# YOCO trunk: gated linear attention, differential attention and two FFN blocks

A Trainium2 kernel in Tile, and a series of changes to it. Each change is traced through the code, then its result is given.

The kernel runs 256 tokens through gated linear attention, an FFN, differential attention and a second FFN. Weights follow one fixed stream: `load` brings 1024-column raws from DRAM on the sync queue, `convert` splits each into an F32R `hi` and a remainder `lo` on ScalarE and VectorE, and `take` hands the pair to the matmuls. In `mm_act` and `triple` each product is three matmuls into PSUM, and some pairs of weight chunks use a seven-product scheme over summed weights and prepared activation `Forms`, recombined by `early` and `late`. `pump` bounds how far conversion runs ahead by `n_free + NRING` and `n_take + cap`, and `defer` with `tick` places normalisation and transposes between matmuls. Semaphores and slots are generated from tracked reads and writes of tiles.

## The inputs

The reference program's inputs, by name, type and shape:

~~~text
x: float32 [1, 256, 2048]
rel_bias_table: float32 [32, 8]
kv_norm_g: float32 [2048]
w_kv: float32 [2048, 4096]
gla_w_in: float32 [1, 2048, 6160]
gla_w_fgate: float32 [1, 16, 1024]
gla_b_fgate: float32 [1, 1024]
gla_norm_g: float32 [1, 512]
gla_w_out: float32 [1, 2048, 2048]
diff_w_q: float32 [1, 2048, 2048]
diff_lam_q1: float32 [1, 128]
diff_lam_k1: float32 [1, 128]
diff_lam_q2: float32 [1, 128]
diff_lam_k2: float32 [1, 128]
diff_subln_g: float32 [1, 256]
diff_w_out: float32 [1, 2048, 2048]
pre_mix_g: float32 [2, 2048]
post_mix_g: float32 [2, 2048]
pre_ffn_g: float32 [2, 2048]
post_ffn_g: float32 [2, 2048]
ffn_w_gate_up: float32 [2, 2048, 11264]
ffn_w_down: float32 [2, 5632, 2048]
~~~

## The kernel

This version passes the check below. Parts that the changes do not touch are left out, as marked.

~~~python
import math
from contextlib import ExitStack
import numpy as np
import concourse.bass as bass
import concourse.tile as tile
from concourse import mybir
from concourse._compat import with_exitstack
from concourse.masks import make_identity
F32 = mybir.dt.float32
F32R = mybir.dt.float32r
U8 = mybir.dt.uint8
AF = mybir.ActivationFunctionType
ALU = mybir.AluOpType
AX = mybir.AxisListType
P = 128
D = 2048
SEQ = 256
KT = D // P
C = 512
D_FF = 5632
GLA_HEADS = 4
GLA_DK = 1024
GATE_RANK = 16
RANKS = 3 * GATE_RANK
GATE_TAU = 16.0
CHUNK = 64
DIFF_HEADS = 8
DIFF_HD = 128
REL_BUCKETS = 32
REL_MAX_EXACT = 16
REL_MAX_DIST = 128
EPS = 1e-6
NEG = -1.0e30
LAMBDA_INIT = 0.8 - 0.6 * math.exp(-0.3 * 1)
FF_GROUPS = ((0, 1), (2, 3), (4, 5), (6, 7), (8,), (9, 10))
FAST_MIX = (0, 2, 4, 6)
FAST_FFN = (0, 2, 3, 4, 6)
FAST_SECOND = (0, 2, 4, 6)
FAST_OUT = (0, 2, 3, 5)
FAST_V = (0, 2, 4, 5)
SKEW, LAST_SKEW = 7, 8
CHAIN = (3, 4, 5, 6)
FIRST_X = {1: [(1, 0), (0, 1)], 3: [(1, 1)], 5: [(0, 2)], 7: [(1, 2)], 9: [(0, 3)], 11: [(1, 3)]}
NRAW, NRING = 5, 9
V_BEGIN, V_EVERY, V_Q = 16, 3, 1
def ffn_pairs(c):
    return FAST_SECOND if c == 1 else FAST_FFN
def ffn_steps():
    steps, waiting = [], []
    for grp in FF_GROUPS:
        for n, c in enumerate(grp):
            steps.append(("up", c))
            if waiting and (n or len(grp) > 1):
                steps.append(waiting.pop(0))
        if len(grp) == 1:
            steps.append(waiting.pop(0))
            waiting.append(("down", grp, (0, 1, 2, 3)))
        else:
            steps.append(("down", grp, (0, 1)))
            waiting.append(("down", grp, (2, 3)))
    return steps + waiting
def down_order(grp, chunks):
    if len(grp) == 2 and chunks == (0, 1):
        return [(c, half + s) for half in (0, 2) for c in chunks for s in range(2)]
    return [(c, s) for c in chunks for s in range(2 * len(grp))]
def weight_stream():
    out = []
    def chunk(name, n, ns=8, s0=0):
        out.extend((name, (n, s0 + s), "plain") for s in range(ns))
    def block(name, n):
        out.extend((name, (n, s), "plain") for s in range(2))
    def duo(c1, c2, fast):
        for s in range(8):
            if s in fast:
# ... lines 75 to 77 left out
    def ffn(i):
        for kind, which, *chunks in ffn_steps():
            if kind == "down":
                out.extend((f"w_d{i}", (c, 2 * which[0] + s), "plain") for c, s in down_order(which, *chunks))
            elif which == 0:
                chunk(f"w_gu{i}", 0)
                chunk(f"w_gu{i}", 11)
            else:
                duo((f"w_gu{i}", which), (f"w_gu{i}", 11 + which), ffn_pairs(which))
# ... lines 87 to 93 left out
    for h in range(1, GLA_HEADS):
        duo(("gla_w_v", h), ("gla_w_r", h), FAST_MIX)
    def middle_duo(name, fast):
        chunk(name, 0)
        duo((name, 1), (name, 2), fast)
        chunk(name, 3)
# ... lines 100 to 109 left out
    return out
def load_list(stream):
    out = []
    for name, idx, kind in stream:
        if kind in ("plain", "beside"):
            out.append((name, idx))
        elif kind == "a":
            out.extend((name, (n, idx[2])) for name, n in idx[:2])
    return out
class Split:
    def __init__(self, tiles):
        self.tiles = tiles
    def part(self, kt, n, sl, which):
        tile, k = self.tiles[kt // 8], kt % 8
        return tile[:, k : k + n, which, sl]
    def hi(self, kt, sl=slice(None)):
        return self.part(kt, 1, sl, 0)[:, 0, :]
    def lo(self, kt, sl=slice(None)):
        return self.part(kt, 1, sl, 1)[:, 0, :]
    def tokens(self, kt, b):
        sl = slice(b * P, (b + 1) * P)
        return self.hi(kt, sl), self.lo(kt, sl)
    def both(self, kt):
        return self.tiles[kt // 8][:, kt % 8, :, :].rearrange("p w t -> p (w t)")
class Forms:
    def __init__(self, pairs, always, tile):
        self.pairs, self.tiles, self.d = pairs, [tile], None
        self.plain = [k for k in range(KT) if k // 2 not in always]
    def all(self, i, p):
        return self.tiles[i // 4][:, i % 4, p, :, :]
    def fast(self, i, which):
        return tuple(self.all(i, p)[:, which, :] for p in range(2))
    def diff(self, kt):
        return tuple(self.d[:, self.plain.index(kt), p, :] for p in range(2))
class Trunk:
    def __init__(self, ctx, tc, t):
        self.ctx, self.tc, self.nc, self.t = ctx, tc, tc.nc, t
        def pool(name, **kw):
            return ctx.enter_context(tc.tile_pool(name=name, bufs=1, **kw))
# ... lines 149 to 154 left out
        self.n = 0
        self.later = []
        self.stream = weight_stream()
        self.loads = load_list(self.stream)
        self.n_used = self.n_done = 0
        self.subs = {}
        self.raws = {}
        self.n_dma = self.n_conv = self.n_take = self.n_free = 0
        self.pool_lo = set()
        self.n_narrow = 0
        self.cap = 2
        self.ident = self.const.tile([P, P], F32, tag="ident", name="ident")
    def uid(self, s):
        self.n += 1
        return f"{s}_{self.n}"
    def acc(self):
        return self.psum.tile([P, C], F32, tag="acc", name=self.uid("acc"), bufs=6)
    def tp(self):
        return self.psum.tile([P, 4, P], F32, tag="tp", name=self.uid("tp"), bufs=2)
    def scratch(self):
        return self.hs.tile([P, C], F32, tag="hs", name=self.uid("hs"), bufs=3)
    def stat(self, w=4):
        return self.const.tile([P, w], F32, tag=f"stat{w}", name=self.uid("st"), bufs=8)
    def keep(self, name, w=1):
        return self.const.tile([P, w], F32, tag=name, name=name)
    def whole(self, i, shape, name, dt=F32):
        return self.big.tile(shape, dt, tag=f"big{i}", name=name)
    def pair(self, i, what):
        return Split([self.whole(2 * i + j, [P, KT // 2, 2, SEQ], f"{what}_{j}", F32R) for j in range(2)])
    def urgent(self, fn):
        def run(*a):
            with self.tc.high_priority():
                fn(*a)
        return run
    def defer(self, ticks, fn):
        self.later.append([ticks, fn])
    def tick(self):
        for e in self.later:
            e[0] -= 1
        due = [e for e in self.later if e[0] <= 0]
        self.later = [e for e in self.later if e[0] > 0]
        for e in due:
            e[1]()
    def load(self):
        name, idx = self.loads[self.n_dma]
        raw = self.ring.tile([P, 1024], F32, tag="raw", name=self.uid("raw"), bufs=NRAW)
        self.nc.sync.dma_start(raw, self.t[name][idx])
        self.raws[self.n_dma] = raw
        self.n_dma += 1
    def raw(self):
        if self.n_dma == self.n_used:
            self.load()
        self.n_used += 1
        return self.raws.pop(self.n_used - 1)
    def places(self, w):
        if w == 1024:
            return [self.ring.tile([P, w], F32R, tag=n, name=self.uid(n), bufs=NRING) for n in ("hi", "lo")]
        pool, bufs, rooms = self.narrow
        turn = self.n_narrow % (bufs + rooms)
        self.n_narrow += 1
        if turn >= bufs:
            return self.room[turn - bufs]
        return [pool.tile([P, w], F32R, tag=n + "5", name=self.uid(n), bufs=bufs) for n in ("hi", "lo")]
    def split_halves(self, src):
        nc = self.nc
        hi, lo = self.places(2 * C)
        for j in range(2):
            sl = slice(j * C, (j + 1) * C)
            nc.vector.tensor_copy(hi[:, sl], src[:, sl])
            nc.vector.tensor_tensor(out=lo[:, sl], in0=src[:, sl], in1=hi[:, sl].bitcast(F32), op=ALU.subtract)
        return hi, lo
    def split(self, src, gp=False):
        nc = self.nc
        w = src.shape[-1]
        hi, lo = self.places(w)
        nc.scalar.copy(hi, src)
        eng = nc.gpsimd if gp else nc.vector
        eng.tensor_tensor(out=lo, in0=src, in1=hi.bitcast(F32), op=ALU.subtract)
        return hi, lo
    def split_beside(self, src):
        hi = self.places(1024)[0]
        self.nc.scalar.copy(hi, src)
        h, v = (a[:, : KT * RANKS].rearrange("p (k r) -> p k r", k=KT) for a in (hi, src))
        self.nc.vector.tensor_tensor(
            out=h[:, :, 2 * GATE_RANK :], in0=v[:, :, 2 * GATE_RANK :], in1=h[:, :, :GATE_RANK].bitcast(F32),
            op=ALU.subtract,
        )
        return hi
    def sums(self):
        nc = self.nc
        r1, r2 = self.pending
        t2 = self.narrow[0].tile([P, C], F32, tag="sum", name=self.uid("sum"))
        def add(out, in0, in1):
            nc.vector.tensor_tensor(out=out, in0=in0, in1=in1, op=ALU.add)
        add(r1[:, :C], r1[:, :C], r2[:, :C])
        add(r2[:, :C], r2[:, :C], r2[:, C:])
        add(t2, r1[:, :C], r2[:, C:])
        add(r1[:, C:], t2, r1[:, C:])
        self.pending = r1, r2, t2
    def convert(self):
        n = self.n_conv
        kind = self.stream[n][2]
        self.n_done += kind in ("plain", "beside", "c", "b")
        if kind == "plain":
            self.subs[n] = self.split(self.raw(), n in self.pool_lo) if n else self.split_halves(self.raw())
        elif kind == "beside":
            self.subs[n] = self.split_beside(self.raw())
        elif kind == "a":
            self.pending = self.raw(), self.raw()
            self.subs[n] = self.split(self.pending[0])
        else:
            if kind == "b":
                self.sums()
            self.subs[n] = self.split(self.pending["cbd".index(kind)])
        self.n_conv += 1
    def pump(self):
        n = len(self.stream)
        while self.n_conv < min(n, self.n_free + NRING, self.n_take + self.cap):
            self.convert()
            while self.n_dma < min(len(self.loads), self.n_done + NRAW):
                self.load()
    def take(self, name, idx, kind="plain"):
        n = self.n_take
        assert self.stream[n] == (name, idx, kind), (self.stream[n], name, idx, kind)
        self.n_take += 1
        self.pump()
        return self.subs.pop(n)
    def free(self):
        self.n_free += 1
        self.cap += self.n_free >= 8
        self.pump()
    def mm_act(self, ps, aT, b, s, wp, ns):
        nc = self.nc
        whi, wlo = wp
        for j in range(2):
            kt = 2 * s + j
            ah = aT.hi(kt, slice(b * P, (b + 1) * P))
            al = aT.lo(kt, slice(b * P, (b + 1) * P))
            rh = whi[:, j * C : (j + 1) * C]
            rl = wlo[:, j * C : (j + 1) * C]
            nc.tensor.matmul(ps, ah, rh, start=(kt == 0), stop=False)
            nc.tensor.matmul(ps, ah, rl, start=False, stop=False)
            nc.tensor.matmul(ps, al, rh, start=False, stop=(kt == 2 * ns - 1))
    def chunk_act(self, aT, w, n, ns, evac, s0=0, head=0, tail=0, hook=None):
        ps = [self.acc(), self.acc()]
        subs = {}
        for s in range(head):
            subs[s] = self.take(w, (n, s0 + s))
            self.mm_act(ps[0], aT, 0, s, subs[s], ns)
            if hook:
                hook(s, 0)
            self.tick()
        for s in range(head):
            self.mm_act(ps[1], aT, 1, s, subs[s], ns)
            if hook:
                hook(s, 1)
            self.free()
            self.tick()
        for s in range(head, ns - tail):
            wp = self.take(w, (n, s0 + s))
            for b in range(2):
                self.mm_act(ps[b], aT, b, s, wp, ns)
                if s == ns - 1:
                    evac(b, ps[b])
                if hook:
                    hook(s, b)
                if b:
                    self.free()
                self.tick()
        if not tail:
            return
        for s in range(ns - tail, ns):
            subs[s] = self.take(w, (n, s0 + s))
            self.mm_act(ps[0], aT, 0, s, subs[s], ns)
            self.tick()
        evac(0, ps[0])
        for s in range(ns - tail, ns):
            self.mm_act(ps[1], aT, 1, s, subs[s], ns)
            self.free()
            self.tick()
        evac(1, ps[1])
    def down_act(self, aT, w, s0, order, ns, evac, skew=0):
        ps, taken = {}, {}
        def run(u, b):
            c, s = order[u]
            if c not in ps:
                ps[c] = [self.acc(), self.acc()]
            if not b:
                taken[u] = self.take(w, (c, s0 + s))
            self.mm_act(ps[c][b], aT, b, s, taken[u], ns)
            if s == ns - 1:
                evac(c, b, ps[c][b])
            if b:
                self.free()
            self.tick()
        n = len(order) - skew
        for u in range(n):
            run(u, 0)
            run(u, 1)
        for b in range(2):
            for u in range(n, len(order)):
                run(u, b)
    def triple(self, ps, a, w, j, first, last):
        nc = self.nc
        ah, al = a
        wh, wl = (t[:, j * C : (j + 1) * C] for t in w)
        nc.tensor.matmul(ps, ah, wh, start=first, stop=False)
        nc.tensor.matmul(ps, ah, wl, start=False, stop=False)
        nc.tensor.matmul(ps, al, wh, start=False, stop=last)
    def duo_act(self, aT, forms, fast, c1, c2, early, late):
        ps = [self.acc() for _ in range(6)] + [self.tp().rearrange("p j t -> p (j t)")]
        for s in range(8):
            k1, k2 = 2 * s, 2 * s + 1
            if s in fast:
# ... lines 369 to 376 left out
                for kind, prods in plan.items():
                    wp = self.take("duo", (c1, c2, s), kind)
                    for j, (bank, (i, which)) in enumerate(prods):
                        plain = kind == "a" or bank == 3
                        a = aT.tokens(i, which) if plain else forms.fast(i, which)
                        stop = last and bank in (0, 5, 6)
                        self.triple(ps[bank], a, wp, j, first, stop)
                    self.free()
                    if kind != "d":
                        self.tick()
                if last:
                    early(ps)
                continue
            for (w, n), pair in ((c1, ((1, 0), (3, 1))), (c2, ((4, 1), (2, 2)))):
                wp = self.take(w, (n, s))
                for bank, which in pair:
                    for j in range(2):
                        a = forms.diff(k1 + j) if which == 2 else aT.tokens(k1 + j, which)
                        self.triple(ps[bank], a, wp, j, False, s == 7 and j == 1)
                    if s == 7:
                        late(bank, ps)
                    if bank in (2, 3):
                        self.free()
                    self.tick()
    def duo_apart(self, aT, forms, fast, chunks, early, late):
        ps = {}
        def add(bank, a, wp, j, last):
            first = bank not in ps
            if first:
                ps[bank] = self.acc() if bank < 6 else self.tp().rearrange("p j t -> p (j t)")
            self.triple(ps[bank], a, wp, j, first, last)
        for s in range(8):
            k1, k2 = 2 * s, 2 * s + 1
            if s not in fast:
                for (w, n), banks in zip(chunks, ((1, 3), (2, 7))):
                    wp = self.take(w, (n, s))
                    for b, bank in enumerate(banks):
                        for j in range(2):
                            add(bank, aT.tokens(k1 + j, b), wp, j, s == 7 and j == 1)
                        if b:
                            self.free()
                        if s == 7:
                            late(bank, ps)
                        self.tick()
                continue
            f, last = forms.pairs.index(s), s == fast[-1]
            plan = {
                "a": ((0, aT.tokens(k1, 0)), (1, aT.tokens(k2, 0))),
                "b": ((6, forms.fast(f, 2)), (2, forms.fast(f, 3))),
                "c": ((4, forms.fast(f, 0)), (3, aT.tokens(k2, 1))),
                "d": ((5, forms.fast(f, 1)),),
            }
            for kind, prods in plan.items():
                wp = self.take("duo", (*chunks, s), kind)
                for j, (bank, a) in enumerate(prods):
                    add(bank, a, wp, j, last and bank in (0, 4, 5, 6))
                self.free()
                if kind != "d":
                    self.tick()
            if last:
                early(ps)
    def rest_of(self, forms, i, name):
        rest = self.whole(i, [P, KT, 2, P], name, F32R)
        m = 4 * max(len(forms.pairs) - 4, 0)
        if m:
            forms.tiles.append(rest[:, :m, :, :].rearrange("p (f w) h t -> p f h w t", w=4))
        n = m + len(forms.plain)
        forms.d = rest[:, m:n, :, :]
        rooms = self.narrow[2]
        room = rest[:, n : n + 4 * rooms, :, :].rearrange("p (r w) h t -> p r (w h t)", w=2)
        self.room = [(room[:, 2 * i, :], room[:, 2 * i + 1, :]) for i in range(rooms)]
    def build_forms(self, aT, forms, rooms):
        nc = self.nc
        def op(out, in0, in1, how):
            nc.vector.tensor_tensor(out=out, in0=in0, in1=in1, op=how)
        def split(dst, src):
            hi, lo = dst
            nc.scalar.copy(hi, src)
            op(lo, src, hi.bitcast(F32), ALU.subtract)
# ... lines 456 to 477 left out
        return fasts, diffs
    def block_w(self, aT, w, n, evac):
        nc = self.nc
        ps = self.acc()
# ... lines 482 to 495 left out
    def summed(self, out, p=P):
        def evac(ps):
            half = self.scratch()[:p, :SEQ]
            self.nc.scalar.copy(half, ps[:p, SEQ:])
            self.nc.vector.tensor_tensor(out=out, in0=ps[:p, :SEQ], in1=half, op=ALU.add)
        return evac
    def split_T(self, dst, kt0, src, b):
        nc = self.nc
        tp = self.tp()
        for j in range(4):
            nc.tensor.transpose(tp[:, j, :], src[:, j * P : (j + 1) * P], self.ident)
        hi, lo = (dst.part(kt0, 4, slice(b * P, (b + 1) * P), i) for i in range(2))
        nc.scalar.copy(hi, tp)
        nc.vector.tensor_tensor(out=lo, in0=tp, in1=hi.bitcast(F32), op=ALU.subtract)
    def rstd(self, ss, n, w, out=None):
        nc = self.nc
        st = self.stat()
# ... lines 513 to 525 left out
    def square(self, src, acc):
        junk = self.hs.tile([P, C], F32, tag="junk", name=self.uid("junk"), bufs=1)
        self.nc.scalar.activation(junk[:, : src.shape[-1]], src, AF.Square, accum_out=acc)
    def gain(self, vec, c):
        g = self.hs.tile([P, C], F32, tag="gain", name=self.uid("gain"), bufs=2)
        self.nc.sync.dma_start(g, vec[:, c * C : (c + 1) * C].partition_broadcast(P))
        return g
    def scaled_T(self, dst, b, c, xc, gi, plain=None):
        nc = self.nc
        tp = self.tp()
        for j in range(4):
            nc.tensor.transpose(tp[:, j, :], xc[:, j * P : (j + 1) * P], self.ident)
        hi, lo = (dst.part(4 * c, 4, slice(b * P, (b + 1) * P), i) for i in range(2))
        g = [self.gcols[:, gi * KT + 4 * c + j : gi * KT + 4 * c + j + 1] for j in range(4)]
        for j in range(4):
            nc.scalar.activation(hi[:, j, :], tp[:, j, :], AF.Copy, scale=g[j])
        for j in range(4):
            nc.vector.scalar_tensor_tensor(
                out=lo[:, j, :], in0=tp[:, j, :], scalar=g[j], in1=hi[:, j, :].bitcast(F32),
                op0=ALU.mult, op1=ALU.subtract,
            )
        if plain is not None:
            nc.scalar.copy(plain[:, 4 * c : 4 * c + 4, b * P : (b + 1) * P], tp)
    def scaled(self, dst, kt, xt, gi):
        nc = self.nc
        hi, lo = dst.hi(kt), dst.lo(kt)
        g = self.gcols[:, gi * KT + kt : gi * KT + kt + 1]
        nc.scalar.activation(hi, xt, AF.Copy, scale=g)
        nc.vector.scalar_tensor_tensor(
            out=lo, in0=xt, scalar=g, in1=hi.bitcast(F32), op0=ALU.mult, op1=ALU.subtract
        )
    def x_square(self, ss, b, c):
        self.square(self.x[:, b, c * C : (c + 1) * C], ss[:, c : c + 1])
    def row_rstd(self, rs, name):
# ... lines 560 to 565 left out
        r = self.const.tile([P, SEQ], F32, tag="row_rstd", name=name)
        nc.scalar.copy(r, ps[:, :2, :].rearrange("p b t -> p (b t)"))
        return r
    def add_norm(self, fgs, b, ss):
        nc = self.nc
        rs = self.rstd(ss, D, 4)
        def pieces():
            for c, fg in enumerate(fgs):
                xc = self.x[:, b, c * C : (c + 1) * C]
                nc.vector.scalar_tensor_tensor(out=xc, in0=fg, scalar=rs, in1=xc, op0=ALU.mult, op1=ALU.add)
                yield xc
        return pieces()
    def keep_busy(self, n, rhs):
        ps = self.acc()
        for i in range(n):
            self.nc.tensor.matmul(ps[:, :P], self.ones, rhs, start=True, stop=True)
    def setup(self):
# ... lines 583 to 585 left out
        self.gcols = const.tile([P, 5 * KT], F32, tag="gcols", name="gcols")
        def load_x(b, c):
            sl = slice(c * C, (c + 1) * C)
            nc.sync.dma_start(self.x[:, b, sl], t["x"][b * P : (b + 1) * P, sl])
# ... lines 590 to 601 left out
        self.ones = const.tile([P, P], F32, tag="ones", name="ones")
# ... lines 603 to 605 left out
        mh = const.tile([P, 1], F32, tag="mhalf", name="mhalf")
        nc.gpsimd.memset(mh, -0.5)
        self.mhalf = mh
        self.scan_mask = const.tile([P, C], F32, tag="scan_mask", name="scan_mask")
# ... lines 610 to 615 left out
        self.tri = const.tile([P, P], U8, tag="tri8", name="tri8")
        nc.vector.tensor_copy(self.tri, tri)
    def setup_diff(self):
        nc, t = self.nc, self.t
        const = self.const
        lv = const.tile([P, 4, P], F32, tag="scan_mask", name="lam_vecs")
        for i, name in enumerate(("q1", "k1", "q2", "k2")):
            nc.sync.dma_start(lv[:, i, :], t["diff_lam_" + name].partition_broadcast(P))
        st = const.tile([P, 8], F32, tag="lamst", name="lam_st")
# ... lines 625 to 634 left out
        tab = const.tile([REL_BUCKETS + 1, DIFF_HEADS], F32, tag="tab", name="tab")
# ... lines 636 to 641 left out
        self.bias_dram = self.dram.tile([DIFF_HEADS, P, 384], F32, tag="bias", name="bias_dram")
        vec = self.dram.tile([DIFF_HEADS, 384], F32, tag="bias_vec", name="bias_vec")
# ... lines 644 to 647 left out
        self.subg = const.tile([P, SEQ], F32, tag="subg", name="subg")
# ... lines 649 to 668 left out
    def gla_decays_2(self, e, decs, h, t1, t2):
# ... lines 670 to 681 left out
        decs[h] = self.const.tile([P, 8], F32, tag="dec", name=f"dec{h}", bufs=2)
        self.defer(2, lambda: self.gla_decays_3(e, decs[h], t1, t2))
    def gla_decays_3(self, e, dec, t1, t2):
        nc = self.nc
        for i, (src, sc) in enumerate(((t1, 1.0), (t1, -1.0), (t2, 1.0))):
# ... lines 687 to 695 left out
        def v4(a):
            return a.rearrange("p (g e t) -> p g e t", g=4, e=2)
# ... lines 698 to 744 left out
    def gla(self, gp, hT, rs):
        nc, t = self.nc, self.t
        self.bf = gp.tile([P, 8], F32, tag="bf", name="bf")
        gn = gp.tile([P, C], F32, tag="gnorm", name="gnorm")
# ... lines 749 to 752 left out
        def r_chunk(hook):
            sr = s5[:, :2, :]
            def gated(b, ps):
                nc.scalar.activation(sr[:, b, :], ps, AF.Silu, scale=rs[b])
                nc.vector.tensor_tensor(out=sr[:, b, :], in0=sr[:, b, :], in1=gn, op=ALU.mult)
            def evac(b, ps):
                self.defer(3, lambda: gated(b, ps))
            self.chunk_act(hT, "gla_w_r", 0, 8, evac, hook=hook, head=2)
            return sr
# ... lines 762 to 793 left out
        def two(i, n):
            return s3[:, i, : 2 * n].rearrange("p (j t) -> p j t", j=2)
        ki, kc, qd, kx, qx = two(0, SEQ), two(1, SEQ), two(2, SEQ), two(3, P), two(4, P)
        ats = [gp.tile([P, 3, P], F32, tag=f"at{h}", name=f"at{h}") for h in range(GLA_HEADS)]
        decs = {}
        def decays(h):
            self.gla_decays(exps[h % 2], decs, glr, h)
# ... lines 801 to 828 left out
        def evac_v(b, ps):
            nc.scalar.activation(v[:, b, :], ps, AF.Identity, scale=rs[b])
        def rest_of_forms():
            self.rest_of(forms, 3, "mix_rest")
            for i, step in enumerate(diffs):
                self.defer(1 + i, step)
# ... lines 835 to 847 left out
        def normed(h, b):
            nc.vector.scalar_tensor_tensor(
                out=o_n[:, b, :], in0=o_n[:, b, :], scalar=self.rstd(sss[b], C, 1), in1=srs[h][:, b, :],
                op0=ALU.mult, op1=ALU.mult,
            )
        def out_T(h, b):
            if len(oT.tiles) == 1 and h == 2:
                oT.tiles.append(self.whole(3, [P, KT // 2, 2, SEQ], "gla_oT1", F32R))
            self.split_T(oT, 4 * h, o_n[:, b, :], b)
# ... lines 857 to 867 left out
        return oT
    def gla_duo(self, hT, forms, h, s5, v, gn, rs):
        nc = self.nc
        sr = s5[:, 2 * (h % 2) : 2 * (h % 2) + 2, :]
        made = []
        def op(out, in0, in1, how):
            nc.vector.tensor_tensor(out=out, in0=in0, in1=in1, op=how)
        def early(ps):
            made.extend((self.scratch(), self.scratch()))
            w, x = made
            nc.scalar.copy(v[:, 0, :], ps[0])
            op(w, ps[5], v[:, 0, :], ALU.subtract)
            op(x, ps[6], w, ALU.subtract)
        def gated(b, src):
            nc.scalar.activation(sr[:, b, :], src, AF.Silu, scale=rs[b])
            self.defer(1, lambda: op(sr[:, b, :], sr[:, b, :], gn, ALU.mult))
        def late(bank, ps):
            w, x = made
            if bank == 1:
                op(v[:, 0, :], ps[1], v[:, 0, :], ALU.add)
                nc.scalar.activation(v[:, 0, :], v[:, 0, :], AF.Identity, scale=rs[0])
            elif bank == 3:
                op(v[:, 1, :], ps[3], x, ALU.add)
                nc.scalar.activation(v[:, 1, :], v[:, 1, :], AF.Identity, scale=rs[1])
            elif bank == 4:
                op(x, ps[4], x, ALU.subtract)
                op(w, ps[4], w, ALU.add)
                gated(1, x)
            else:
                op(w, ps[2], w, ALU.add)
                gated(0, w)
        self.duo_act(hT, forms, FAST_MIX, ("gla_w_v", h), ("gla_w_r", h), early, late)
        return sr
    def proj_out(self, aT, w, post, after, name, i, narrow, begin, reload_at, reload):
        nc = self.nc
        ss = [self.stat(), self.stat()]
# ... lines 904 to 907 left out
        def op(out, in0, in1, how):
            nc.vector.tensor_tensor(out=out, in0=in0, in1=in1, op=how)
        def part(b, c):
            if not f:
                f.append(self.whole(5, [P, 2, D], name))
            return f[0][:, b, c * C : (c + 1) * C]
        def next_gain(c):
            gains[c] = self.gain(post, c)
        def form_steps():
# ... lines 917 to 919 left out
            for j, step in enumerate(self.build_forms(aT, forms, rooms)[0]):
                self.defer(1 + 3 * j, step)
        def evac(c):
            def run(b, ps):
                op(part(b, c), ps, gains[c], ALU.mult)
                self.square(ps, ss[b][:, c : c + 1])
                if c == 3:
                    after(b, self.add_norm([part(b, i) for i in range(4)], b, ss[b]))
            return run
# ... lines 929 to 933 left out
        made = []
        def early(ps):
            made.extend((self.scratch(), self.scratch()))
            v, y = made
            p1, x = part(0, 1), part(1, 1)
            nc.scalar.copy(p1, ps[0])
            op(v, ps[5], p1, ALU.subtract)
            op(x, ps[6], v, ALU.subtract)
            op(y, ps[4], x, ALU.subtract)
            op(v, ps[4], v, ALU.add)
        def late(bank, ps):
            b, c = {1: (0, 1), 3: (1, 1), 2: (0, 2), 7: (1, 2)}[bank]
            fc = part(b, c)
            op(fc, ps[bank], fc if c == 1 else made[b], ALU.add)
            self.square(fc, ss[b][:, c : c + 1])
            op(fc, fc, gains[c], ALU.mult)
        self.duo_apart(aT, forms, FAST_OUT, ((w, 1), (w, 2)), early, late)
        self.defer(5, lambda: next_gain(3))
        self.chunk_act(aT, w, 3, 8, self.urgent(evac(3)), tail=SKEW)
    def gated_duo(self, hT, forms, w, c, rs, new_sg):
        nc = self.nc
        made = []
        def op(out, in0, in1, how):
            nc.vector.tensor_tensor(out=out, in0=in0, in1=in1, op=how)
        def gated(b, up):
            sg = made[0]
            nc.vector.scalar_tensor_tensor(
                out=sg[:, b, :], in0=up, scalar=rs[b], in1=sg[:, b, :], op0=ALU.mult, op1=ALU.mult
            )
        def early(ps):
            made.extend((new_sg(), self.scratch(), self.scratch()))
            sg, v, y = made
            nc.scalar.copy(sg[:, 0, :], ps[0])
            op(v, ps[5], sg[:, 0, :], ALU.subtract)
            op(sg[:, 1, :], ps[6], v, ALU.subtract)
            op(y, ps[4], sg[:, 1, :], ALU.subtract)
            op(v, ps[4], v, ALU.add)
        def late(bank, ps):
            sg, v, y = made
            if bank in (1, 3):
                b = bank // 2
                op(sg[:, b, :], ps[bank], sg[:, b, :], ALU.add)
                nc.scalar.activation(sg[:, b, :], sg[:, b, :], AF.Silu, scale=rs[b])
            else:
                b, part = (0, v) if bank == 2 else (1, y)
                op(part, ps[bank], part, ALU.add)
                gated(b, part)
        self.duo_apart(hT, forms, ffn_pairs(c), ((w, c), (w, 11 + c)), early, late)
        return made[0]
    def ffn(self, fp, hT, rs, gi, wgu, wd, post, after, name, reload, side=None):
        nc = self.nc
        self.narrow, self.n_narrow = (fp, 0, 3), 0
        forms = Forms(FAST_FFN, range(8), self.whole(4, [P, 4, 2, 4, P], f"{name}_fast", F32R))
        self.rest_of(forms, 2 * gi + 1, f"{name}_rest")
        temp = self.whole(5, [P, 4, C], f"{name}_temp")
        rooms = [(temp[:, 2 * (i % 2), :], temp[:, 2 * (i % 2) + 1, :]) for i in range(len(FAST_FFN) + 1)]
        steps = sum(self.build_forms(hT, forms, rooms), [])
        ss = [self.stat(), self.stat()]
        gTs, gains = {}, {}
        first, last = FF_GROUPS[0], FF_GROUPS[-1]
        def gate_T(sg, c):
            grp = next(g for g in FF_GROUPS if c in g)
            if c == grp[0]:
                gTs[grp] = Split([self.whole(2 * gi, [P, KT // 2, 2, SEQ], f"{name}_gT{c}", F32R)])
            for b in range(2):
                self.split_T(gTs[grp], 4 * grp.index(c), sg[:, b, :], b)
        def new_sg():
            return fp.tile([P, 2, C], F32, tag="sg", name=self.uid("sg"))
        def gated_first():
            sg = new_sg()
            def evac_gate(b, ps):
                nc.scalar.activation(sg[:, b, :], ps, AF.Silu, scale=rs[b])
            def evac_up(b, ps):
                nc.vector.scalar_tensor_tensor(
                    out=sg[:, b, :], in0=ps, scalar=rs[b], in1=sg[:, b, :], op0=ALU.mult, op1=ALU.mult
                )
            self.chunk_act(hT, wgu, 0, 8, evac_gate, head=SKEW)
            for j, step in enumerate(steps):
                self.defer(2 * j + 1, step)
            self.chunk_act(hT, wgu, 11, 8, evac_up)
            return sg
        def evac(grp, c, b, ps):
            fc = f[0][:, b, c * C : (c + 1) * C]
            if grp == first:
                nc.scalar.copy(fc, ps)
                return
            nc.vector.tensor_tensor(out=fc, in0=ps, in1=fc, op=ALU.add)
            if grp == last:
                self.square(fc, ss[b][:, c : c + 1])
                fg = self.scratch() if c == 3 else fc
                nc.vector.tensor_tensor(out=fg, in0=fc, in1=gains[c], op=ALU.mult)
                if c == 3:
                    fgs = [f[0][:, b, i * C : (i + 1) * C] for i in range(3)] + [fg]
                    after(b, self.add_norm(fgs, b, ss[b]))
        f = []
        plan = ffn_steps()
        for n, (kind, which, *chunks) in enumerate(plan):
            if kind == "up":
                sg = self.gated_duo(hT, forms, wgu, which, rs, new_sg) if which else gated_first()
                follow = plan[n + 1]
                wait = 4
                if follow[0] == "down" and which not in follow[1]:
                    wait = 2 * len(down_order(*follow[1:])) + 1
                self.defer(wait, lambda sg=sg, c=which: gate_T(sg, c))
                continue
            chunks, skew = chunks[0], 0
            if not f:
                f.append(self.whole(5, [P, 2, D], name))
                if side:
                    self.defer(20, side)
            if which == last:
                if chunks[0] == 0:
                    reload()
                else:
                    skew = LAST_SKEW
                for c in chunks:
                    gains[c] = self.gain(post, c)
            def done(c, b, ps, grp=which):
                (self.urgent(evac) if skew else evac)(grp, c, b, ps)
            self.down_act(gTs[which], wd, 2 * which[0], down_order(which, chunks), 2 * len(which), done, skew)
    def values(self, vp, aT, rs, i, steps, every):
        nc = self.nc
        v = self.whole(5, [P, 2, D], "v_sh")
        forms = Forms(FAST_V, range(8), None)
        self.narrow, self.n_narrow = (vp, 3, 0), 0
        def part(b, c):
            return v[:, b, c * C : (c + 1) * C]
        def op(out, in0, in1, how):
            nc.vector.tensor_tensor(out=out, in0=in0, in1=in1, op=how)
        def form_steps():
            forms.tiles = [self.whole(i, [P, 4, 2, 4, P], "v_fast", F32R)]
            rooms = [(part(0, 1 + n % 2), part(1, 1 + n % 2)) for n in range(5)]
            for n, step in enumerate(self.build_forms(aT, forms, rooms)[0]):
                self.defer(1 + V_EVERY * n, step)
        def evac(c):
            def run(b, ps):
                nc.scalar.activation(part(b, c), ps, AF.Identity, scale=rs[b])
            return run
        self.defer(V_BEGIN, form_steps)
        self.chunk_act(aT, "w_v", 0, 8, evac(0), head=SKEW)
        made = []
        def early(ps):
            made.extend((self.scratch(), self.scratch()))
            u, y = made
            p1, x = part(0, 1), part(1, 1)
            nc.scalar.copy(p1, ps[0])
            op(u, ps[5], p1, ALU.subtract)
            op(x, ps[6], u, ALU.subtract)
            op(y, ps[4], x, ALU.subtract)
            op(u, ps[4], u, ALU.add)
        def late(bank, ps):
            b, c = {1: (0, 1), 3: (1, 1), 2: (0, 2), 7: (1, 2)}[bank]
            vc = part(b, c)
            op(vc, ps[bank], vc if c == 1 else made[b], ALU.add)
            nc.scalar.activation(vc, vc, AF.Identity, scale=rs[b])
        for n, step in enumerate(steps[: len(steps) // 2]):
            self.defer(V_Q + every * n, step)
        self.chunk_act(aT, "w_v", 3, 8, evac(3))
        self.duo_apart(aT, forms, FAST_V, (("w_v", 1), ("w_v", 2)), early, late)
        for step in steps[len(steps) // 2 :]:
            step()
        return v
    def diff_stages(self, dp, oT, q, kT, v, h):
        nc = self.nc
        ctx = {}
        bias = dp.tile([P, SEQ], F32, tag="bias", name=f"bias{h}")
        src = self.bias_dram[h]
        nc.sync.dma_start(bias, bass.AP(tensor=src.tensor, offset=src.offset + 127, ap=[[383, P], [1, SEQ]]))
        def scores():
            ctx["s"] = []
            for b in range(2):
# ... lines 1105 to 1111 left out
                s = dp.tile([P, 2, n], F32, tag=f"s{b}", name=f"s{h}_{b}")
# ... lines 1113 to 1132 left out
        def a_T():
# ... lines 1134 to 1137 left out
            ctx["aT"] = dp.tile([P, 3, P], F32, tag="aT", name=f"aT{h}")
# ... lines 1139 to 1168 left out
        for subs, fn in ((3, scores), (6, combine), (9, a_T), (11, att_v), (13, normed), (14, out_T)):
            self.defer(subs, self.urgent(fn) if h == DIFF_HEADS - 1 else fn)
    def norm_to(self, dst, gi, rs, name, plain=None):
        def after(b, xs):
            xc = []
            ss = self.stat()
            for c in range(4):
                self.defer(1 + c // 2, self.urgent(lambda: xc.append(next(xs))))
                self.defer(CHAIN[c], self.urgent(lambda c=c: self.scaled_T(dst, b, c, xc[c], gi, plain)))
                self.defer(11 + c // 2, lambda c=c: self.x_square(ss, b, c))
            self.defer(13, lambda: rs.append(self.rstd(ss, D, 4, self.keep(f"{name}{b}"))))
        return after
    def run(self):
# ... lines 1182 to 1185 left out
        rs = []
        def reload(src, name):
            self.x = self.whole(4, [P, 2, D], name)
            for b in range(2):
                nc.sync.dma_start(self.x[:, b, :], src[b])
        with tc.tile_pool(name="gla", bufs=1) as gp:
            oT = self.gla(gp, hT, rs)
            rs = []
            x_mix0 = self.dram.tile([2, P, D], F32, tag="x_mix0", name="x_mix0")
            hT = Split([])
            norm = self.norm_to(hT, 1, rs, "rs_ffn0_")
            def stored(b, xs, hT=hT, norm=norm):
                hT.tiles = hT.tiles or self.pair(0, "h_ffn0").tiles
                norm(b, xs)
                self.defer(4, lambda: nc.sync.dma_start(x_mix0[b], self.x[:, b, :]))
# ... lines 1201 to 1204 left out
        x_dram = self.dram.tile([2, P, D], F32, tag="x_dram", name="x_dram")
        hkv, rs_kv = [], []
        with tc.tile_pool(name="ffn0", bufs=1) as fp:
            def after(b, xs):
                if b == 0:
                    hkv.append(self.pair(0, "h_kv"))
                    self.xT = self.whole(3, [P, KT, SEQ], "x_T")
                    self.norm_kv = self.norm_to(hkv[0], 2, rs_kv, "rs_kv_", self.xT)
                self.norm_kv(b, xs)
                self.defer(4, lambda: nc.sync.dma_start(x_dram[b], self.x[:, b, :]))
            self.ffn(fp, hT, rs, 1, "w_gu0", "w_d0", t["post_ffn_g"][0:1], after, "f_ffn0", lambda: reload(x_mix0, "x_ffn0"), self.setup_diff)
        hq = Split([None, None])
        def q_norm(kt):
            i = kt // 8
            hq.tiles[i] = hq.tiles[i] or self.whole(2 + 2 * i, [P, KT // 2, 2, SEQ], f"h_q{i}", F32R)
            self.scaled(hq, kt, self.xT[:, kt, :], 3)
        q_steps = [lambda kt=(i + 8) % KT: q_norm(kt) for i in range(KT)]
        with tc.tile_pool(name="values", bufs=1) as vp:
            v = self.values(vp, hkv[0], rs_kv, 2, q_steps, 1)
        with tc.tile_pool(name="diff", bufs=1) as dp:
# ... lines 1225 to 1237 left out
            for h in range(DIFF_HEADS):
                q = dp.tile([P, 2, SEQ], F32, tag="q", name=f"q{h}", bufs=2)
# ... lines 1240 to 1251 left out
            x_mix1 = self.dram.tile([2, P, D], F32, tag="x_mix1", name="x_mix1")
            norm = self.norm_to(hT, 4, rs, "rs_ffn1_")
            def stored(b, xs):
                hT.tiles = hT.tiles or self.pair(1, "h_ffn1").tiles
                norm(b, xs)
                self.defer(4, lambda: nc.sync.dma_start(x_mix1[b], self.x[:, b, :]))
# ... lines 1258 to 1261 left out
        with tc.tile_pool(name="ffn1", bufs=1) as fp:
            def store(b, xs):
                for c, xc in enumerate(xs):
                    nc.sync.dma_start(t["out"][b * P : (b + 1) * P, c * C : (c + 1) * C], xc)
            self.ffn(fp, hT, rs, 0, "w_gu1", "w_d1", t["post_ffn_g"][1:2], store, "f_ffn1", lambda: reload(x_mix1, "x_ffn1"))
@with_exitstack
def yoco_trunk(ctx: ExitStack, tc: tile.TileContext, tensors):
    Trunk(ctx, tc, tensors).run()
def _act(w):
    k, n = w.shape
    return w.reshape(k // 256, 2, P, n // C, C).transpose(3, 0, 2, 1, 4).reshape(n // C, k // 256, P, 1024)
def _wst(w):
    k, n = w.shape
    return w.reshape(2, 8, P, n // P, P).transpose(3, 0, 2, 1, 4).reshape(n // P, 2, P, 1024)
# ... lines 1276 to 1328 left out
def kernel(**inputs):
# ... lines 1330 to 1334 left out
    for name, a in _layout(inputs).items():
        a = np.ascontiguousarray(a)
        arrays[f"in_{name}_dram"] = a
        tensors[name] = nc.dram_tensor(
            f"in_{name}_dram", a.shape, mybir.dt.from_np(a.dtype), kind="ExternalInput"
        ).ap()
    tensors["out"] = nc.dram_tensor("out_0_dram", (SEQ, D), F32, kind="ExternalOutput").ap()
# ... lines 1342 to 1346 left out
~~~

## The check

Each version is built for the chip and then run in the instruction-level simulator with its race detector on. The run must end, and the outputs must be finite and agree with the reference within bounds. A version can fail by a data race (a PSUM bank conflict among them), a semaphore race, a deadlock, NaN or inf, wrong values, a read of memory that it has not written, or a refusal by the build. The simulator fills memory that was never written with NaN and refuses most reads of bytes that still belong to an earlier tile. Tile gives a tile its slot at its first write; tiles of one tag take their slots in the order in which the code first writes them, while other ready work may be reordered; a deadlock over slots is found when the kernel is built.

## Change 1, to the kernel above

~~~diff
--- before.py
+++ after.py
@@ -42,6 +42,7 @@
 CHAIN = (3, 4, 5, 6)
 FIRST_X = {1: [(1, 0), (0, 1)], 3: [(1, 1)], 5: [(0, 2)], 7: [(1, 2)], 9: [(0, 3)], 11: [(1, 3)]}
 NRAW, NRING = 5, 9
+LO_BY_DMA, LO_EVERY = ("w_d1",), 4
 V_BEGIN, V_EVERY, V_Q = 16, 3, 1
 def ffn_pairs(c):
     return FAST_SECOND if c == 1 else FAST_FFN
@@ -231,6 +232,13 @@
         eng = nc.gpsimd if gp else nc.vector
         eng.tensor_tensor(out=lo, in0=src, in1=hi.bitcast(F32), op=ALU.subtract)
         return hi, lo
+    def split_by_dma(self, src, name, idx):
+        nc = self.nc
+        hi, lo = self.places(2 * C)
+        nc.scalar.activation(lo, src, AF.Copy, scale=-1.0)
+        nc.gpsimd.dma_start(lo, self.t[name][idx], accum_op=ALU.add)
+        nc.scalar.copy(hi, src)
+        return hi, lo
     def split_beside(self, src):
         hi = self.places(1024)[0]
         self.nc.scalar.copy(hi, src)
@@ -256,7 +264,11 @@
         kind = self.stream[n][2]
         self.n_done += kind in ("plain", "beside", "c", "b")
         if kind == "plain":
-            self.subs[n] = self.split(self.raw(), n in self.pool_lo) if n else self.split_halves(self.raw())
+            name, idx, _ = self.stream[n]
+            if name in LO_BY_DMA and n % LO_EVERY == 0:
+                self.subs[n] = self.split_by_dma(self.raw(), name, idx)
+            else:
+                self.subs[n] = self.split(self.raw(), n in self.pool_lo) if n else self.split_halves(self.raw())
         elif kind == "beside":
             self.subs[n] = self.split_beside(self.raw())
         elif kind == "a":
~~~

Each plain `w_d1` piece whose stream index is a multiple of four now gets its `lo` from a negated `nc.scalar.activation` copy of `src` plus an accumulating `nc.gpsimd.dma_start` from DRAM, in place of a subtraction. Two things are to be checked: whether the F32 source accumulated into the F32R `lo` leaves exactly `src` minus the rounded `hi`, and whether that DMA is ordered after the activation's write and before the matmuls' reads of `lo`.

`split_by_dma` writes `lo` with `scale=-1.0` and `hi` with `nc.scalar.copy`, both on ScalarE, from the same `src`, into F32R tiles of the ring. The scale changes only the sign, so both writes round the same magnitude and `lo` holds minus `hi`. The DMA's source `self.t[name][idx]` is the `(name, idx)` that `load_list` queued for this plain piece, so it adds the same 128 by 1024 F32 values. The sum is `src` minus `hi`, stored as F32R just as the subtraction in `split` stores it. The Trainium skill's page "DMA: Bandwidth & Descriptors" requires GpSimd for accumulation and for a float32r destination, and this queue is GpSimd's.

The activation writes `lo`, the DMA reads and writes it, and `mm_act` reads it as `rl`. All three name one tracked tile, so the DMA waits for ScalarE and the matmuls wait for its full completion count. Nothing touches those bytes between. `lo` and `hi` have separate tags, and `n_free + NRING` keeps at most nine unfreed. The DRAM input is never written.

Verdict: it passes the check.

Result: the version passed the check.

## Change 2, to the kernel above

~~~diff
--- before.py
+++ after.py
@@ -1,5 +1,5 @@
 import math
-from contextlib import ExitStack
+from contextlib import ExitStack, contextmanager
 import numpy as np
 import concourse.bass as bass
 import concourse.tile as tile
@@ -34,7 +34,7 @@
 LAMBDA_INIT = 0.8 - 0.6 * math.exp(-0.3 * 1)
 FF_GROUPS = ((0, 1), (2, 3), (4, 5), (6, 7), (8,), (9, 10))
 FAST_MIX = (0, 2, 4, 6)
-FAST_FFN = (0, 2, 3, 4, 6)
+FAST_FFN = (0, 2, 3, 4, 5, 6)
 FAST_SECOND = (0, 2, 4, 6)
 FAST_OUT = (0, 2, 3, 5)
 FAST_V = (0, 2, 4, 5)
@@ -42,6 +42,7 @@
 CHAIN = (3, 4, 5, 6)
 FIRST_X = {1: [(1, 0), (0, 1)], 3: [(1, 1)], 5: [(0, 2)], 7: [(1, 2)], 9: [(0, 3)], 11: [(1, 3)]}
 NRAW, NRING = 5, 9
+EARLY_BEHIND, LATE_BEHIND, DOWN_BEHIND, GATE_BEHIND = 3, 3, 0, 0
 V_BEGIN, V_EVERY, V_Q = 16, 3, 1
 def ffn_pairs(c):
     return FAST_SECOND if c == 1 else FAST_FFN
@@ -158,6 +159,7 @@
         self.loads = load_list(self.stream)
         self.n_used = self.n_done = 0
         self.subs = {}
+        self.parts = {}
         self.raws = {}
         self.n_dma = self.n_conv = self.n_take = self.n_free = 0
         self.pool_lo = set()
@@ -227,9 +229,11 @@
         nc = self.nc
         w = src.shape[-1]
         hi, lo = self.places(w)
-        nc.scalar.copy(hi, src)
+        cast = nc.scalar.copy(hi, src)
         eng = nc.gpsimd if gp else nc.vector
-        eng.tensor_tensor(out=lo, in0=src, in1=hi.bitcast(F32), op=ALU.subtract)
+        rest = eng.tensor_tensor(out=lo, in0=src, in1=hi.bitcast(F32), op=ALU.subtract)
+        if not gp:
+            self.parts[self.n_conv] = cast.ins, rest.ins
         return hi, lo
     def split_beside(self, src):
         hi = self.places(1024)[0]
@@ -279,11 +283,20 @@
         self.n_take += 1
         self.pump()
         return self.subs.pop(n)
+    @contextmanager
+    def behind(self, ahead):
+        made = [n for n in self.parts if n < self.n_take + ahead]
+        if not made or not ahead:
+            yield
+            return
+        cast, rest = self.parts[max(made)]
+        with self.tc.issue_after(cast), self.tc.issue_after(rest):
+            yield
     def free(self):
         self.n_free += 1
         self.cap += self.n_free >= 8
         self.pump()
-    def mm_act(self, ps, aT, b, s, wp, ns):
+    def mm_act(self, ps, aT, b, s, wp, ns, onto=False):
         nc = self.nc
         whi, wlo = wp
         for j in range(2):
@@ -292,9 +305,9 @@
             al = aT.lo(kt, slice(b * P, (b + 1) * P))
             rh = whi[:, j * C : (j + 1) * C]
             rl = wlo[:, j * C : (j + 1) * C]
-            nc.tensor.matmul(ps, ah, rh, start=(kt == 0), stop=False)
-            nc.tensor.matmul(ps, ah, rl, start=False, stop=False)
-            nc.tensor.matmul(ps, al, rh, start=False, stop=(kt == 2 * ns - 1))
+            nc.tensor.matmul(ps, ah, rh, start=(kt == 0 and not onto), stop=False, skip_group_check=onto)
+            nc.tensor.matmul(ps, ah, rl, start=False, stop=False, skip_group_check=onto)
+            nc.tensor.matmul(ps, al, rh, start=False, stop=(kt == 2 * ns - 1), skip_group_check=onto)
     def chunk_act(self, aT, w, n, ns, evac, s0=0, head=0, tail=0, hook=None):
         ps = [self.acc(), self.acc()]
         subs = {}
@@ -333,15 +346,18 @@
             self.free()
             self.tick()
         evac(1, ps[1])
-    def down_act(self, aT, w, s0, order, ns, evac, skew=0):
+    def down_act(self, aT, w, s0, order, ns, evac, skew=0, base=None):
         ps, taken = {}, {}
         def run(u, b):
             c, s = order[u]
             if c not in ps:
                 ps[c] = [self.acc(), self.acc()]
+                if base:
+                    for i in range(2):
+                        self.nc.scalar.copy(ps[c][i], base(c, i))
             if not b:
                 taken[u] = self.take(w, (c, s0 + s))
-            self.mm_act(ps[c][b], aT, b, s, taken[u], ns)
+            self.mm_act(ps[c][b], aT, b, s, taken[u], ns, base is not None)
             if s == ns - 1:
                 evac(c, b, ps[c][b])
             if b:
@@ -385,7 +401,8 @@
                     if kind != "d":
                         self.tick()
                 if last:
-                    early(ps)
+                    with self.behind(EARLY_BEHIND):
+                        early(ps)
                 continue
             for (w, n), pair in ((c1, ((1, 0), (3, 1))), (c2, ((4, 1), (2, 2)))):
                 wp = self.take(w, (n, s))
@@ -394,7 +411,8 @@
                         a = forms.diff(k1 + j) if which == 2 else aT.tokens(k1 + j, which)
                         self.triple(ps[bank], a, wp, j, False, s == 7 and j == 1)
                     if s == 7:
-                        late(bank, ps)
+                        with self.behind(LATE_BEHIND):
+                            late(bank, ps)
                     if bank in (2, 3):
                         self.free()
                     self.tick()
@@ -416,7 +434,8 @@
                         if b:
                             self.free()
                         if s == 7:
-                            late(bank, ps)
+                            with self.behind(LATE_BEHIND):
+                                late(bank, ps)
                         self.tick()
                 continue
             f, last = forms.pairs.index(s), s == fast[-1]
@@ -434,7 +453,8 @@
                 if kind != "d":
                     self.tick()
             if last:
-                early(ps)
+                with self.behind(EARLY_BEHIND):
+                    early(ps)
     def rest_of(self, forms, i, name):
         rest = self.whole(i, [P, KT, 2, P], name, F32R)
         m = 4 * max(len(forms.pairs) - 4, 0)
@@ -982,7 +1002,7 @@
         return made[0]
     def ffn(self, fp, hT, rs, gi, wgu, wd, post, after, name, reload, side=None):
         nc = self.nc
-        self.narrow, self.n_narrow = (fp, 0, 3), 0
+        self.narrow, self.n_narrow = (fp, 2, 2), 0
         forms = Forms(FAST_FFN, range(8), self.whole(4, [P, 4, 2, 4, P], f"{name}_fast", F32R))
         self.rest_of(forms, 2 * gi + 1, f"{name}_rest")
         temp = self.whole(5, [P, 4, C], f"{name}_temp")
@@ -996,7 +1016,8 @@
             if c == grp[0]:
                 gTs[grp] = Split([self.whole(2 * gi, [P, KT // 2, 2, SEQ], f"{name}_gT{c}", F32R)])
             for b in range(2):
-                self.split_T(gTs[grp], 4 * grp.index(c), sg[:, b, :], b)
+                with self.behind(GATE_BEHIND):
+                    self.split_T(gTs[grp], 4 * grp.index(c), sg[:, b, :], b)
         def new_sg():
             return fp.tile([P, 2, C], F32, tag="sg", name=self.uid("sg"))
         def gated_first():
~~~

`FAST_FFN` gains a sixth pair, the FFN's narrow places become two pool buffers and two rooms, and `behind` queues `early` and `late` after upcoming splits. Two things are to be checked: whether no split named by `behind` waits for a slot or bank that the queued `early` or `late` must free, and whether `rest_of` fits the extra forms and both rooms in `rest` without overlap.

`behind` searches `self.parts`, which holds only splits already traced, and picks the highest index below `self.n_take + 3`. `pump` converts item n only while n is below `self.n_free + NRING`, so the matmuls that read a reused ring slot are traced before the split that takes it over. It loads raws only below `self.n_done + NRAW`. The named `cast` and `rest` therefore wait only on earlier work, and the PSUM banks of those matmuls were opened earlier too. `early` and `late` are traced afterwards, so the added edges point backwards and close no circle. `DOWN_BEHIND` and `GATE_BEHIND` are 0 and `base` is None, so nothing else moves.

`rest` has 16 entries of 2 by 128 words. Six pairs give `m` = 8, `range(8)` leaves `forms.plain` empty, and n = 8. Forms 4 and 5 fill entries 0 to 7. Two rooms take `4 * rooms` = 8 entries, 8 to 15, as four 512-word pieces. Only kind `d` is narrow, at most one in any four consecutive items, so nine unfreed items hold at most three, against four places.

Verdict: it passes the check.

Result: the version passed the check.

## Change 3, on top of change 2

~~~diff
--- before.py
+++ after.py
@@ -43,6 +43,7 @@
 FIRST_X = {1: [(1, 0), (0, 1)], 3: [(1, 1)], 5: [(0, 2)], 7: [(1, 2)], 9: [(0, 3)], 11: [(1, 3)]}
 NRAW, NRING = 5, 9
 EARLY_BEHIND, LATE_BEHIND, DOWN_BEHIND, GATE_BEHIND = 3, 3, 0, 0
+NEW_SUMS = ('w_g',)
 V_BEGIN, V_EVERY, V_Q = 16, 3, 1
 def ffn_pairs(c):
     return FAST_SECOND if c == 1 else FAST_FFN
@@ -159,6 +160,7 @@
         self.loads = load_list(self.stream)
         self.n_used = self.n_done = 0
         self.subs = {}
+        self.turned = self.split_off = None
         self.parts = {}
         self.raws = {}
         self.n_dma = self.n_conv = self.n_take = self.n_free = 0
@@ -231,7 +233,8 @@
         hi, lo = self.places(w)
         cast = nc.scalar.copy(hi, src)
         eng = nc.gpsimd if gp else nc.vector
-        rest = eng.tensor_tensor(out=lo, in0=src, in1=hi.bitcast(F32), op=ALU.subtract)
+        with self.past(self.split_off):
+            rest = eng.tensor_tensor(out=lo, in0=src, in1=hi.bitcast(F32), op=ALU.subtract)
         if not gp:
             self.parts[self.n_conv] = cast.ins, rest.ins
         return hi, lo
@@ -255,6 +258,24 @@
         add(t2, r1[:, :C], r2[:, C:])
         add(r1[:, C:], t2, r1[:, C:])
         self.pending = r1, r2, t2
+    def add(self, out, in0, in1):
+        return self.nc.vector.tensor_tensor(out=out, in0=in0, in1=in1, op=ALU.add)
+    def convert_ffn(self, kind):
+        if kind == "a":
+            self.pending = self.raw(), self.raw()
+            return self.split(self.pending[0])
+        if kind == "b":
+            r1, r2 = self.pending
+            t1 = self.narrow[0].tile([P, C], F32, tag="sum", name=self.uid("sum"))
+            self.pending = r1, r2, t1
+            with self.tc.issue_after(self.parts[self.n_conv - 1][1]):
+                self.add(t1, r1[:, :C], r2[:, :C])
+            self.add(r2[:, :C], r2[:, :C], r2[:, C:])
+            self.add(r1[:, :C], t1, r2[:, C:])
+            self.add(r1[:, C:], r1[:, :C], r1[:, C:])
+            return self.split(r2)
+        r1, r2, t1 = self.pending
+        return self.split(r1 if kind == "c" else t1)
     def convert(self):
         n = self.n_conv
         kind = self.stream[n][2]
@@ -263,6 +284,8 @@
             self.subs[n] = self.split(self.raw(), n in self.pool_lo) if n else self.split_halves(self.raw())
         elif kind == "beside":
             self.subs[n] = self.split_beside(self.raw())
+        elif self.stream[n][1][0][0][:3] in NEW_SUMS:
+            self.subs[n] = self.convert_ffn(kind)
         elif kind == "a":
             self.pending = self.raw(), self.raw()
             self.subs[n] = self.split(self.pending[0])
@@ -453,8 +476,7 @@
                 if kind != "d":
                     self.tick()
             if last:
-                with self.behind(EARLY_BEHIND):
-                    early(ps)
+                early(ps)
     def rest_of(self, forms, i, name):
         rest = self.whole(i, [P, KT, 2, P], name, F32R)
         m = 4 * max(len(forms.pairs) - 4, 0)
@@ -550,20 +572,30 @@
         g = self.hs.tile([P, C], F32, tag="gain", name=self.uid("gain"), bufs=2)
         self.nc.sync.dma_start(g, vec[:, c * C : (c + 1) * C].partition_broadcast(P))
         return g
+    @contextmanager
+    def past(self, ins):
+        if ins is None:
+            yield
+            return
+        with self.tc.issue_after(ins):
+            yield
     def scaled_T(self, dst, b, c, xc, gi, plain=None):
         nc = self.nc
         tp = self.tp()
         for j in range(4):
-            nc.tensor.transpose(tp[:, j, :], xc[:, j * P : (j + 1) * P], self.ident)
+            last = nc.tensor.transpose(tp[:, j, :], xc[:, j * P : (j + 1) * P], self.ident)
+        self.turned = last.ins
         hi, lo = (dst.part(4 * c, 4, slice(b * P, (b + 1) * P), i) for i in range(2))
         g = [self.gcols[:, gi * KT + 4 * c + j : gi * KT + 4 * c + j + 1] for j in range(4)]
         for j in range(4):
             nc.scalar.activation(hi[:, j, :], tp[:, j, :], AF.Copy, scale=g[j])
         for j in range(4):
-            nc.vector.scalar_tensor_tensor(
+            last = nc.vector.scalar_tensor_tensor(
                 out=lo[:, j, :], in0=tp[:, j, :], scalar=g[j], in1=hi[:, j, :].bitcast(F32),
                 op0=ALU.mult, op1=ALU.subtract,
             )
+        if plain is not None and b == 0:
+            self.split_off = last.ins
         if plain is not None:
             nc.scalar.copy(plain[:, 4 * c : 4 * c + 4, b * P : (b + 1) * P], tp)
     def scaled(self, dst, kt, xt, gi):
@@ -1034,18 +1066,16 @@
             self.chunk_act(hT, wgu, 11, 8, evac_up)
             return sg
         def evac(grp, c, b, ps):
-            fc = f[0][:, b, c * C : (c + 1) * C]
-            if grp == first:
+            fc = part(c, b)
+            if grp != last:
                 nc.scalar.copy(fc, ps)
                 return
-            nc.vector.tensor_tensor(out=fc, in0=ps, in1=fc, op=ALU.add)
-            if grp == last:
-                self.square(fc, ss[b][:, c : c + 1])
-                fg = self.scratch() if c == 3 else fc
-                nc.vector.tensor_tensor(out=fg, in0=fc, in1=gains[c], op=ALU.mult)
-                if c == 3:
-                    fgs = [f[0][:, b, i * C : (i + 1) * C] for i in range(3)] + [fg]
-                    after(b, self.add_norm(fgs, b, ss[b]))
+            self.square(ps, ss[b][:, c : c + 1])
+            nc.vector.tensor_tensor(out=fc, in0=ps, in1=gains[c], op=ALU.mult)
+            if c == 3:
+                after(b, self.add_norm([part(i, b) for i in range(4)], b, ss[b]))
+        def part(c, b):
+            return f[0][:, b, c * C : (c + 1) * C]
         f = []
         plan = ffn_steps()
         for n, (kind, which, *chunks) in enumerate(plan):
@@ -1061,7 +1091,7 @@
             if not f:
                 f.append(self.whole(5, [P, 2, D], name))
                 if side:
-                    self.defer(20, side)
+                    self.defer(5, side)
             if which == last:
                 if chunks[0] == 0:
                     reload()
@@ -1070,8 +1100,13 @@
                 for c in chunks:
                     gains[c] = self.gain(post, c)
             def done(c, b, ps, grp=which):
-                (self.urgent(evac) if skew else evac)(grp, c, b, ps)
-            self.down_act(gTs[which], wd, 2 * which[0], down_order(which, chunks), 2 * len(which), done, skew)
+                if skew:
+                    self.urgent(evac)(grp, c, b, ps)
+                else:
+                    with self.behind(DOWN_BEHIND):
+                        evac(grp, c, b, ps)
+            base = None if which == first else part
+            self.down_act(gTs[which], wd, 2 * which[0], down_order(which, chunks), 2 * len(which), done, skew, base)
     def values(self, vp, aT, rs, i, steps, every):
         nc = self.nc
         v = self.whole(5, [P, 2, D], "v_sh")
~~~

FFN weight sums move to `convert_ffn`, later splits queue behind `split_off`, and down projections copy earlier partial sums into PSUM and accumulate without `start`. Two things are to be checked: whether `duo_apart`'s plan pairs the `c` and `d` weights, now `r1` and `t1`, with the right forms and banks, and whether every seeded `acc` bank has its written-bits set across all columns when `mm_act` runs with `onto`.

Call a fast pair's halves r1 = (a, b) and r2 = (c, d). In the version it starts from, `sums` leaves r1 = (a+c, a+b+c+d), r2 = (c+d, d) and t2 = a+c+d. `plan` gives `forms.fast(f, 0)` times a+c to bank 4 under kind `c`, and `forms.fast(f, 1)` times a+c+d to bank 5 under kind `d`. `convert_ffn` puts a+c in `t1` and a+c+d in `r1[:, :C]`, then returns `self.split(r1 if kind == "c" else t1)`. `plan` is unchanged, so banks 4 and 5 each multiply by the other's weights.

The seeded banks are sound. Before the first seeded `down_act`, `duo_apart` for chunk 3 has opened six `acc` tiles together, each written over 512 columns and 128 partitions. The Trainium skill's page "PSUM — Partial Sum Buffer" says ScalarE writes leave the bits alone, so `onto` adds to the seed.

`early` subtracts from `ps[5]` into `v`, subtracts that `v` from `ps[6]` into `sg[:, 1, :]`, and uses `ps[4]` for `y` and `v`. The gate of token block 1 and the up values of both blocks are wrong in chunks 1 to 10 of both FFNs, so the output disagrees with the reference.

Verdict: it gives wrong values.

Result: the version gave wrong values.

~~~text
output 0 (1, 256, 2048): relative error 9.100e-01 (under 2e-2 is asked for); farthest at (0, 190, 175): -7.86775541305542 for 2.816761016845703
~~~

## Change 4, on top of change 2

~~~diff
--- before.py
+++ after.py
@@ -43,6 +43,7 @@
 FIRST_X = {1: [(1, 0), (0, 1)], 3: [(1, 1)], 5: [(0, 2)], 7: [(1, 2)], 9: [(0, 3)], 11: [(1, 3)]}
 NRAW, NRING = 5, 9
 EARLY_BEHIND, LATE_BEHIND, DOWN_BEHIND, GATE_BEHIND = 3, 3, 0, 0
+NEW_SUMS = ('w_g',)
 V_BEGIN, V_EVERY, V_Q = 16, 3, 1
 def ffn_pairs(c):
     return FAST_SECOND if c == 1 else FAST_FFN
@@ -159,6 +160,7 @@
         self.loads = load_list(self.stream)
         self.n_used = self.n_done = 0
         self.subs = {}
+        self.split_off = None
         self.parts = {}
         self.raws = {}
         self.n_dma = self.n_conv = self.n_take = self.n_free = 0
@@ -231,7 +233,8 @@
         hi, lo = self.places(w)
         cast = nc.scalar.copy(hi, src)
         eng = nc.gpsimd if gp else nc.vector
-        rest = eng.tensor_tensor(out=lo, in0=src, in1=hi.bitcast(F32), op=ALU.subtract)
+        with self.past(self.split_off):
+            rest = eng.tensor_tensor(out=lo, in0=src, in1=hi.bitcast(F32), op=ALU.subtract)
         if not gp:
             self.parts[self.n_conv] = cast.ins, rest.ins
         return hi, lo
@@ -255,6 +258,24 @@
         add(t2, r1[:, :C], r2[:, C:])
         add(r1[:, C:], t2, r1[:, C:])
         self.pending = r1, r2, t2
+    def add(self, out, in0, in1):
+        return self.nc.vector.tensor_tensor(out=out, in0=in0, in1=in1, op=ALU.add)
+    def convert_ffn(self, kind):
+        if kind == "a":
+            self.pending = self.raw(), self.raw()
+            return self.split(self.pending[0])
+        if kind == "b":
+            r1, r2 = self.pending
+            t1 = self.narrow[0].tile([P, C], F32, tag="sum", name=self.uid("sum"))
+            self.pending = r1, r2, t1
+            with self.tc.issue_after(self.parts[self.n_conv - 1][1]):
+                self.add(t1, r1[:, :C], r2[:, :C])
+            self.add(r2[:, :C], r2[:, :C], r2[:, C:])
+            self.add(r1[:, :C], t1, r2[:, C:])
+            self.add(r1[:, C:], r1[:, :C], r1[:, C:])
+            return self.split(r2)
+        r1, r2, t1 = self.pending
+        return self.split(r1 if kind == "c" else t1)
     def convert(self):
         n = self.n_conv
         kind = self.stream[n][2]
@@ -263,6 +284,8 @@
             self.subs[n] = self.split(self.raw(), n in self.pool_lo) if n else self.split_halves(self.raw())
         elif kind == "beside":
             self.subs[n] = self.split_beside(self.raw())
+        elif self.stream[n][1][0][0][:3] in NEW_SUMS:
+            self.subs[n] = self.convert_ffn(kind)
         elif kind == "a":
             self.pending = self.raw(), self.raw()
             self.subs[n] = self.split(self.pending[0])
@@ -439,11 +462,12 @@
                         self.tick()
                 continue
             f, last = forms.pairs.index(s), s == fast[-1]
+            new = chunks[0][0][:3] in NEW_SUMS
             plan = {
                 "a": ((0, aT.tokens(k1, 0)), (1, aT.tokens(k2, 0))),
                 "b": ((6, forms.fast(f, 2)), (2, forms.fast(f, 3))),
-                "c": ((4, forms.fast(f, 0)), (3, aT.tokens(k2, 1))),
-                "d": ((5, forms.fast(f, 1)),),
+                "c": ((5 if new else 4, forms.fast(f, 1 if new else 0)), (3, aT.tokens(k2, 1))),
+                "d": ((4 if new else 5, forms.fast(f, 0 if new else 1)),),
             }
             for kind, prods in plan.items():
                 wp = self.take("duo", (*chunks, s), kind)
@@ -550,6 +574,13 @@
         g = self.hs.tile([P, C], F32, tag="gain", name=self.uid("gain"), bufs=2)
         self.nc.sync.dma_start(g, vec[:, c * C : (c + 1) * C].partition_broadcast(P))
         return g
+    @contextmanager
+    def past(self, ins):
+        if ins is None:
+            yield
+            return
+        with self.tc.issue_after(ins):
+            yield
     def scaled_T(self, dst, b, c, xc, gi, plain=None):
         nc = self.nc
         tp = self.tp()
@@ -560,10 +591,12 @@
         for j in range(4):
             nc.scalar.activation(hi[:, j, :], tp[:, j, :], AF.Copy, scale=g[j])
         for j in range(4):
-            nc.vector.scalar_tensor_tensor(
+            last = nc.vector.scalar_tensor_tensor(
                 out=lo[:, j, :], in0=tp[:, j, :], scalar=g[j], in1=hi[:, j, :].bitcast(F32),
                 op0=ALU.mult, op1=ALU.subtract,
             )
+        if plain is not None and b == 0:
+            self.split_off = last.ins
         if plain is not None:
             nc.scalar.copy(plain[:, 4 * c : 4 * c + 4, b * P : (b + 1) * P], tp)
     def scaled(self, dst, kt, xt, gi):
~~~

FFN weight sums move to `convert_ffn`, `duo_apart` exchanges banks 4 and 5 and their forms for those weights, and `lo` subtractions queue behind `split_off`. Two things are to be checked: whether the sums left in `r1`, `r2` and `t1` match the form and bank that each kind gets in `plan`, and whether `scaled_T`'s `split_off` instruction never depends on a split queued behind it.

Call a fast pair's halves r1 = (a, b) and r2 = (c, d). In `convert_ffn`, kind `b` forms t1 = a+c, then r2 = (c+d, d), then r1 = (a+c+d, a+b+c+d). With `new` true, `c` splits r1: a+c+d meets `forms.fast(f, 1)` in bank 5 and a+b+c+d meets `aT.tokens(k2, 1)` in bank 3. `d` splits `t1`: a+c meets `forms.fast(f, 0)` in bank 4. These are the products that `sums` fed to banks 5, 3 and 4, and r2 is unchanged for banks 6 and 2. `convert` and `duo_apart` test the same name, which the assertion in `take` ties together, so both switch alike.

`split_off` is set only where `plain` is given and b is 0, to a VectorE instruction reading `tp` and `hi`. With `LAST_SKEW` 8, block 0's four `scaled_T` calls fall three to six ticks after its last evacuation, inside block 1's eight units. Their `tp`, `xc` and `dst` depend on work traced before. A split queued behind `split_off` is traced after it, and a later `split_off` constrains only still later splits, so every edge points backwards and no circle forms.

Verdict: it passes the check.

Result: the version passed the check.
